# A change to a kernel

A Trainium2 kernel in raw Bass. Each change is traced through the code before it is run; then its result is given, and at the end why.

## The inputs

From the reference program:

~~~python
D_MODEL = 1024
BATCH = 1
SEQ = 1024
DEPTH = 2
DEC_BATCH = 8
DEC_SEQ = 1
PAST_LEN = 2048
PAGE_SIZE = 128
N_MIXERS = 2
HEAD_DIM = 64
RWKV_HEADS = D_MODEL // HEAD_DIM
DECAY_LORA = 64
AAA_LORA = 64
GATE_LORA = 128
N_MIX_VEC = 6
ATT_HEADS = D_MODEL // HEAD_DIM
KV_HEADS = 4
GROUP = ATT_HEADS // KV_HEADS
WINDOW = 128
ATT_BLOCK = 128
ROPE_DIM = HEAD_DIM // 4
ROPE_THETA = 500000.0
D_FF = 4 * D_MODEL
N_RWKV = (DEPTH + N_MIXERS - 1) // N_MIXERS
N_ATTN = DEPTH // N_MIXERS
NORM_EPS = 1e-6
LNX_EPS = 64e-5
N_ADA = 6
kernel_name = 'rwkv7_swa_sink_hybrid_decode_step'
~~~

The reference program's inputs, by name, type and shape:

~~~text
x_prompt: float32 [1, 1024, 1024]
x_sample: float32 [8, 1, 1024]
c_prompt: float32 [1, 1024]
c_sample: float32 [8, 1024]
state_wkv: float32 [1, 8, 16, 64, 64]
state_shift: float32 [1, 8, 1024]
cache_k: float32 [1, 8, 128, 4, 64]
cache_v: float32 [1, 8, 128, 4, 64]
norm1_g: float32 [2, 1024]
norm2_g: float32 [2, 1024]
ada_w: float32 [2, 1024, 6144]
ada_b: float32 [2, 6144]
mlp_up: float32 [2, 1024, 4096]
mlp_down: float32 [2, 4096, 1024]
final_g: float32 [1024]
rw_mix: float32 [1, 6, 1024]
rw_wr: float32 [1, 1024, 1024]
rw_wk: float32 [1, 1024, 1024]
rw_wv: float32 [1, 1024, 1024]
rw_wo: float32 [1, 1024, 1024]
rw_w0: float32 [1, 1024]
rw_w1: float32 [1, 1024, 64]
rw_w2: float32 [1, 64, 1024]
rw_a0: float32 [1, 1024]
rw_a1: float32 [1, 1024, 64]
rw_a2: float32 [1, 64, 1024]
rw_g1: float32 [1, 1024, 128]
rw_g2: float32 [1, 128, 1024]
rw_kk: float32 [1, 1024]
rw_ka: float32 [1, 1024]
rw_rk: float32 [1, 16, 64]
rw_lnx_g: float32 [1, 1024]
rw_lnx_b: float32 [1, 1024]
at_wqkv: float32 [1, 1024, 1536]
at_bqkv: float32 [1, 1536]
at_wo: float32 [1, 1024, 1024]
at_sink: float32 [1, 16]
~~~

## The kernel

This version passes the check below. Parts that the changes do not touch are left out, as marked.

~~~python
from contextlib import ExitStack, contextmanager
import numpy as np
import concourse.bass as bass
from concourse import mybir
F32 = mybir.dt.float32
F32R = mybir.dt.float32r
ALU = mybir.AluOpType
ACT = mybir.ActivationFunctionType
AX = mybir.AxisListType.X
D = 1024
DB = D // 128
SEQ = 1024
DEC = 8
NV = 1 + DEC
TOK = SEQ + DEC
NT = 3
TT = TOK // NT
# ... lines 18 to 21 left out
N_ADA = 6
# ... lines 23 to 34 left out
PARAM_AT = {}
# ... lines 36 to 38 left out
        PARAM_AT[_name] = _at
# ... lines 40 to 47 left out
def shape_constants():
# ... lines 49 to 67 left out
    inv = (np.float32(500000.0) ** (-np.arange(8, dtype=np.float32) / np.float32(8))).astype(np.float32)
# ... lines 69 to 76 left out
class Chain:
    def __init__(self, eng, sem, per=0, i=0, base=0):
        self.eng, self.sem, self.n = eng, sem, 0
        self.start = i * per + base
        self.per = per
# ... lines 82 to 85 left out
class Net:
    def semaphore(self, name):
        self.sems.append(self.nc.alloc_semaphore(name=name))
        return self.sems[-1]
@contextmanager
def stage(net):
    net.sems = []
# ... lines 93 to 95 left out
def tiles(ap, n=TT):
    return ap.rearrange("p (n t) -> p n t", t=n)
def blk(ap, i):
    return ap[:, bass.ds(i, 1), :].rearrange("p a n -> p (a n)")
def build(nc, io):
    with ExitStack() as root:
        net = Net()
        net.nc, net.io = nc, io
        def sb(name, shape, dt=F32):
            return root.enter_context(nc.sbuf_tensor(name, shape, dt))
# ... lines 106 to 111 stand in the diff
        net.scratch = scratch
        net.x_saved = scratch("x_saved", [128, DB, TOK])
        net.hx_saved = scratch("hx_saved", [128, DB, 1 + TOK])
        net.sL, net.sLm, net.sA, net.sG, net.sRt, net.sAt, net.sBt, net.sKt, net.sBS, net.sBV = (
            scratch("scr_" + n, [DB, 128, TOK]) for n in ("L", "Lm", "A", "G", "Rt", "At", "Bt", "Kt", "BS", "BV"))
        net.sM = scratch("scr_M", [NCH, DB, 128, C])
        net.sT = scratch("scr_T", [NCH, DB, 128, C])
        net.sV = scratch("scr_V", [TOK, D])
        net.sY = scratch("scr_Y", [TOK, D])
        net.sSmp = scratch("scr_Smp", [6, DEC, D])
# ... lines 122 to 149 left out
        net.X = sb("X", [128, DB, TOK])
# ... lines 151 to 179 left out
def operands(net, ctx, tag, with_weights=True):
    nc = net.nc
    net.HH = ctx.enter_context(nc.sbuf_tensor(f"{tag}_HH", [128, DB, TOK], F32R))
    net.HL = ctx.enter_context(nc.sbuf_tensor(f"{tag}_HL", [128, DB, TOK], F32R))
    if with_weights:
        weights(net, ctx, tag)
def weights(net, ctx, tag):
    nc = net.nc
    net.wraw = ctx.enter_context(nc.sbuf_tensor(f"{tag}_wraw", [128, 2, DB, 128], F32))
    net.wH = ctx.enter_context(nc.sbuf_tensor(f"{tag}_wH", [128, 2, DB, 128], F32R))
    net.wL = ctx.enter_context(nc.sbuf_tensor(f"{tag}_wL", [128, 2, DB, 128], F32R))
# ... lines 191 to 202 stand in the diff
        def sem(name):
            return net.semaphore(name)
# ... lines 205 to 224 stand in the diff
        block = ctx.enter_context(nc.Block())
        turns = [("param", None)] + [("c", i) for i in range(2)] + [("x", (t, h)) for t in range(DB) for h in range(2)] + [("xs", h) for h in range(2)]
        @block.sync
        def _(sp):
            sp.dma_start(net.const[:], io["const_small"]).then_inc(s_const, 16)
            sp.dma_start(crow[0:1, :], io["c_prompt"]).then_inc(s_c, 16)
            sp.dma_start(crow[1:NV, :], io["c_sample"]).then_inc(s_c, 16)
            sp.wait_ge(s_rows0, 1)
            for t, table in enumerate(PARAM_TABLES):
                for name, n in table:
                    at = PARAM_AT[name] - 128 * t
# ... lines 236 to 246 stand in the diff
                pool.dma_start(xrow[:, t, :], io["x_prompt"][0, t * 128:(t + 1) * 128, :]).then_inc(s_x, 16)
            pool.dma_start(xsrow[:], io["x_sample"].rearrange("b o d -> (b o) d")).then_inc(s_x, 16)
        @block.scalar
# ... lines 250 to 258 stand in the diff
                if n >= 2:
                    pe.wait_ge(s_tp_free, n - 1)
                if what == "param":
# ... lines 262 to 268 left out
                elif what == "x":
                    t, h = arg
                    pe.wait_ge(s_x, 16 * (DB + 1))
                    for q in range(4):
                        ins = pe.transpose(bank[:, q, :], xrow[:, t, (4 * h + q) * 128:(4 * h + q + 1) * 128], ident)
                else:
                    for q in range(4):
# ... lines 276 to 297 stand in the diff
            dve.tensor_tensor(crow[:], crow[:], csig[:], ALU.mult).then_inc(s_sil, 1)
            dve.wait_ge(s_sil0, 1)
            for n, (what, arg) in enumerate(turns):
                bank = tp[n % 2]
                dve.wait_ge(s_tp, n + 1)
                if what == "param":
                    dve.tensor_copy(net.param[:].rearrange("p (t n) -> p t n", t=3), bank[:, 0:3, :]).then_inc(s_tp_free, 1)
# ... lines 305 to 311 left out
                    dve.tensor_copy(net.X[:, 4 * h:4 * h + 4, t * 128:(t + 1) * 128], bank[:]).then_inc(s_tp_free, 1)
# ... lines 313 to 337 stand in the diff
class Norm:
    def __init__(self, net, ctx, tag, gain, shift, keep=None, split=True, sq=None, rs=None, ps=None):
        nc = net.nc
        self.net, self.gain, self.shift, self.keep, self.split = net, gain, shift, keep, split
        sem = lambda name: net.semaphore(f"{tag}_{name}")
        self.sq = ctx.enter_context(nc.sbuf_tensor(f"{tag}_sq", [128, 2, TOK], F32)) if sq is None else sq
        self.rs = ctx.enter_context(nc.sbuf_tensor(f"{tag}_rs", [128, TOK], F32)) if rs is None else rs
        self.ps = ctx.enter_context(nc.psum_tensor(f"{tag}_ps", [128, NT, 512], F32)) if ps is None else ps
        self.s_sq, self.s_used, self.s_sum = sem("sq"), sem("sq_used"), sem("sum")
        self.s_mean, self.s_root, self.s_rs = sem("mean"), sem("root"), sem("rs")
        self.s_xn, self.s_h, self.s_hi, self.s_lo = sem("xn"), sem("h"), sem("hi"), sem("lo")
        self.s_smp, self.s_dv = sem("smp"), sem("dv")
    def pe(self, pe):
        ones = c_(self.net, "ones")
        for b in range(DB):
            pe.wait_ge(self.s_sq, b + 1)
# ... lines 354 to 357 left out
        net = self.net
# ... lines 359 to 376 left out
        net = self.net
# ... lines 378 to 401 left out
        net = self.net
# ... lines 403 to 405 left out
class Panels:
    LOW0, DONE0 = 2, 2 * NT
    def __init__(self, net, ctx, tag, cols=128):
        nc = net.nc
        self.net, self.cols = net, cols
        sem = lambda name: net.semaphore(f"{tag}_{name}")
        self.acc = ctx.enter_context(nc.psum_tensor(f"{tag}_acc", [128, NT, 512], F32))
        self.landed = [sem("landed0"), sem("landed1")]
        self.high, self.low = sem("high"), sem("low")
        self.done, self.free = sem("acc_done"), sem("acc_free")
    def load(self, sp, p, s, src):
        sp.wait_ge(self.low, p + 1)
        sp.dma_start(self.net.wraw[:, s, :, 0:self.cols], src).then_inc(self.landed[s], 16)
    def split(self, pool, p, s, i):
        net = self.net
# ... lines 421 to 427 left out
    def multiply(self, pe, p, s, hi, lo, ready=None, free=None):
        net = self.net
# ... lines 430 to 443 left out
    def summed(self, eng, p, n):
        eng.wait_ge(self.done, p * NT + n + 1 + self.DONE0)
def panel_of(w, m):
    return w[:, bass.ds(m, 128)].rearrange("(k p) m -> p k m", p=128)
# ... lines 448 to 452 left out
        ins = dve.scalar_tensor_tensor(out=X[:, a:z], in0=pan.acc[:, n, 0:z - a], scalar=blk(gate, m)[:, 0:1], in1=X[:, a:z], op0=ALU.mult, op1=ALU.add)
# ... lines 454 to 459 left out
    nc, io = net.nc, net.io
# ... lines 461 to 464 left out
        def sb(name, shape, dt=F32):
            return ctx.enter_context(nc.sbuf_tensor(f"mlp{layer}_{name}", shape, dt))
        def sem(name):
            return net.semaphore(f"mlp{layer}_{name}")
# ... lines 469 to 472 left out
        pan = Panels(net, ctx, f"mlp{layer}p")
        s_relu, s_sqr, s_gh, s_gl, s_smp = sem("relu"), sem("sqr"), sem("gh"), sem("gl"), sem("smp")
        s_added = sem("added")
        block = ctx.enter_context(nc.Block())
# ... lines 477 to 535 left out
def row(scratch, b):
    return scratch[bass.ds(b, 1)].rearrange("a p t -> p (a t)")
def stage_norm1_rwkv(net):
    nc, io = net.nc, net.io
    with ExitStack() as ctx:
        norm = Norm(net, ctx, "rn", net.gain[:, 0], mod_part(net, 0, 0), keep=net.hx[:, :, 1:1 + TOK], split=False)
        sem = lambda name: net.semaphore(f"rn_{name}")
        srow = ctx.enter_context(nc.sbuf_tensor("shift_rows", [DEC, D], F32))
        last = ctx.enter_context(nc.sbuf_tensor("last_rows", [NV, D], F32))
        tp = [ctx.enter_context(nc.psum_tensor(f"rn_tp{i}", [128, 4, 128], F32)) for i in range(2)]
        s_in, s_tp, s_prev, s_last, s_out, s_zero = sem("in"), sem("tp"), sem("prev"), sem("last"), sem("out"), sem("zero")
        ident = c_(net, "ident")
        block = ctx.enter_context(nc.Block())
# ... lines 549 to 586 left out
    def __init__(self, net, ctx, tag, which, s_hx=None):
        self.net, self.at, self.s_hx = net, PARAM_AT["rw_mix"] + 8 * which, s_hx
        sem = lambda name: net.semaphore(f"{tag}_{name}")
        self.buf = ctx.enter_context(net.nc.sbuf_tensor(f"{tag}_xm", [128, 2, TOK], F32))
        self.s_d, self.s_xm, self.s_hi, self.s_lo = sem("d"), sem("xm"), sem("hi"), sem("lo")
    def act(self, act):
        for b in range(DB):
            act.wait_ge(self.s_xm, b + 1)
            act.activation(self.net.HH[:, b, :], self.buf[:, b % 2, :], ACT.Copy).then_inc(self.s_hi, 1)
    def dve(self, dve):
        net = self.net
# ... lines 598 to 613 left out
def stage_lora(net, which):
    nc, io = net.nc, net.io
    tag = f"lora_{which}"
    R = {"w": 64, "a": 64, "g": 128}[which]
    first, second = io[f"rw_{which}1"][0], io[f"rw_{which}2"][0]
# ... lines 619 to 621 left out
        def sb(name, shape, dt=F32):
            return ctx.enter_context(nc.sbuf_tensor(f"{tag}_{name}", shape, dt))
        def sem(name):
            return net.semaphore(f"{tag}_{name}")
        mix = Mix(net, ctx, tag, {"w": 1, "a": 4, "g": 5}[which])
        pan = Panels(net, ctx, tag, R)
# ... lines 628 to 632 left out
        ps = ctx.enter_context(nc.psum_tensor(f"{tag}_ps", [128, NT, 512], F32))
        s_w2, s_in, s_ps, s_ps_free = sem("w2"), sem("inner"), sem("ps"), sem("ps_free")
        s_out, s_dv, s_ready = sem("sig"), sem("dv"), sem("ready")
        s_stored = [sem("stored0"), sem("stored1")]
        block = ctx.enter_context(nc.Block())
# ... lines 638 to 701 left out
def stage_r(net):
    nc, io = net.nc, net.io
    with ExitStack() as ctx:
        def sb(name, shape, dt=F32):
            return ctx.enter_context(nc.sbuf_tensor(f"r_{name}", shape, dt))
        def sem(name):
            return net.semaphore(f"r_{name}")
        mix = Mix(net, ctx, "r", 0)
        pan = Panels(net, ctx, "rp")
        L, Rt = sb("L", [128, 2, TOK]), sb("Rt", [128, 2, TOK])
        s_L, s_P, s_Rt, s_st = [sem("L0"), sem("L1")], sem("P"), sem("Rt"), [sem("st0"), sem("st1")]
        block = ctx.enter_context(nc.Block())
# ... lines 714 to 743 left out
        def _(dve):
# ... lines 745 to 751 left out
            with dve.Fori(0, DB // 2) as j:
                for s in range(2):
                    dve.wait_ge(s_P, j * 2 + s + 1)
                    dve.wait_ge(s_st[s], j * 16 + 16)
                    for n in range(NT):
# ... lines 757 to 759 left out
                        ins.then_inc(pan.free, 1)
                    dve.wait_ge(pan.free, (j * 2 + s) * NT + 2 * NT)
                    dve.sem_inc(s_Rt, 1)
def stage_k(net):
    nc, io = net.nc, net.io
    with ExitStack() as ctx:
        def sb(name, shape, dt=F32):
# ... lines 767 to 780 stand in the diff
        s_M, s_Mev, s_Mst = sem("M"), sem("Mev"), sem("Mst")
# ... lines 782 to 788 stand in the diff
        DV = 8
        block = ctx.enter_context(nc.Block())
        def col(name, b):
            at = PARAM_AT[name]
            return net.param[:, bass.ds(b + at, 1)]
        @block.sync
        def _(sp):
            def body(b, s, i):
                pan.load(sp, b, s, panel_of(w, b * 128))
                sp.wait_ge(s_out, b + 1)
                sp.wait_ge(s_M, b + 1)
                sp.wait_ge(s_st[s], i * 48 + 48)
                for buf, src in ((A, net.sA), (L, net.sL), (Lm, net.sLm), (Rt, net.sRt)):
                    sp.dma_start(buf[:, s, :], row(src, b)).then_inc(s_ld[s], 16)
            around(sp, body)
        @block.gpsimd
        def _(pool):
            with pool.Fori(0, DB // 2) as j:
                for s in range(2):
# ... lines 808 to 818 stand in the diff
                pe.wait_ge(s_Mev, b + 1)
# ... lines 820 to 825 left out
            def squares(b):
# ... lines 827 to 881 stand in the diff
                for dst, src in ((net.sAt, Lm[:, s, :]), (net.sBt, A[:, s, :]), (net.sKt, am[:])):
                    act.dma_start(row(dst, b), src).then_inc(s_st[s], 16)
# ... lines 884 to 891 left out
        def _(dve):
            dve.sem_inc(pan.low, pan.LOW0)
# ... lines 894 to 900 stand in the diff
            dve.sem_inc(s_Mst, 16)
# ... lines 902 to 904 left out
            dve.tensor_scalar(omka[:], ka, -1.0, 1.0, ALU.mult, ALU.add).then_inc(s_dv, 1)
            at = CONST_AT["lt"]
            lt = net.const[:, at:at + C].unsqueeze(1).to_broadcast([128, NCH, C])
            def mask_systems(b):
# ... lines 909 to 921 stand in the diff
                ch.link(dve.tensor_scalar(k[:], k[:], col("rw_kk", b), 1024.0, ALU.mult, ALU.mult))
                if not (isinstance(b, int) and b == 0):
# ... lines 924 to 935 stand in the diff
                assert ch.n == DV
            around(dve, body)
            mask_systems(DB - 1)
def around(eng, body):
    body(0, 0, 0)
    with eng.Fori(0, DB // 2 - 1) as i:
        body(i * 2 + 1, 1, i)
        body(i * 2 + 2, 0, i + 1)
    body(DB - 1, 1, DB // 2 - 1)
def stage_v(net):
    nc, io = net.nc, net.io
    with ExitStack() as ctx:
        def sb(name, shape, dt=F32):
            return ctx.enter_context(nc.sbuf_tensor(f"v_{name}", shape, dt))
        def sem(name):
            return net.semaphore(f"v_{name}")
        with ExitStack() as mctx:
            net.hx = mctx.enter_context(nc.sbuf_tensor("hx_again", [128, DB, 1 + TOK], F32))
            s_hx = [sem(f"hx{b}") for b in range(DB)]
            mix = Mix(net, mctx, "v", 3, s_hx)
# ... lines 956 to 962 left out
        pan = Panels(net, ctx, "vp")
        v, bs = sb("v", [128, 2, TOK]), sb("bs", [128, 2, TOK])
        tok, stok = sb("tok", [128, 2, 4, 128]), sb("stok", [DEC, 128])
        Z, tmp = sb("Z", [128, 2, C * C]), sb("tmp", [128, 2, 1024])
# ... lines 967 to 972 stand in the diff
        systems = lambda t: t.rearrange("(g c) b (r s) t -> g (c b r) (s t)", g=2, r=2)
        block = ctx.enter_context(nc.Block())
        @block.sync
# ... lines 976 to 987 stand in the diff
                sp.dma_start(systems(net.sT)[g], Z[:, g, :]).then_inc(s_zst, 16)
            sp.wait_ge(s_zst, 32)
        @block.gpsimd
        def _(pool):
            def product(b, s, i):
                pool.wait_ge(s_v, b * NT + NT)
                pool.wait_ge(s_bs[s], i * 16 + 16)
                pool.tensor_tensor(bs[:, s, :], bs[:, s, :], v[:, s, :], ALU.mult).then_inc(s_bv, 1)
            def body(b, s, i):
                pan.split(pool, b, s, i)
                if not (isinstance(b, int) and b == 0):
                    product(b - 1, 1 - s, i + s - 1)
# ... lines 1000 to 1002 left out
        def _(pe):
            def turn(b, s):
                pe.wait_ge(s_v, b * NT + NT)
                for h in range(2):
                    pe.wait_ge(s_tev, b * 3 + h + 1)
                    for q in range(4):
                        t = (4 * h + q) * 128
                        ins = pe.transpose(tb[h][:, q, :], v[:, s, t:t + 128], ident)
# ... lines 1011 to 1021 stand in the diff
            def out(b):
                act.wait_ge(s_vst, b * 48 + 48)
                for h in range(2):
                    act.wait_ge(s_t, b * 3 + h + 1)
                    act.activation(tok[:, h], tb[h][:], ACT.Copy).then_inc(s_tev, 1)
                act.wait_ge(s_t, b * 3 + 3)
                act.activation(stok[:], tb[2][0:DEC, 0, :], ACT.Copy).then_inc(s_tev, 1)
# ... lines 1029 to 1031 left out
                    act.dma_start(cols[512 * h:512 * h + 512].rearrange("(q p) c -> p q c", p=128), tok[:, h]).then_inc(s_vst, 16)
                act.dma_start(cols[SEQ:TOK], stok[:]).then_inc(s_vst, 16)
# ... lines 1034 to 1040 stand in the diff
                for n in range(NT):
                    t = slice(n * TT, (n + 1) * TT)
                    pan.summed(act, b, n)
# ... lines 1044 to 1057 stand in the diff
            for s in range(2):
                act.wait_ge(s_bvst[s], 16 * (DB // 2) + 16)
        @block.vector
        def _(dve):
            dve.sem_inc(pan.low, pan.LOW0)
            dve.sem_inc(pan.done, pan.DONE0)
# ... lines 1064 to 1069 stand in the diff
            n = 0
            for s in range(1, C - 1):
                for g in range(2):
# ... lines 1073 to 1077 left out
                    dve.tensor_tensor(p, z[:, 0:s, s:s + 1].to_broadcast(shape), z[:, s:s + 1, s + 1:C].to_broadcast(shape), ALU.mult).then_inc(s_z, 1)
                    n += 1
                for g in range(2):
# ... lines 1081 to 1083 left out
                    dve.wait_ge(s_z, n - 1)
# ... lines 1085 to 1090 stand in the diff
        def sb(name, shape, dt=F32):
            return ctx.enter_context(nc.sbuf_tensor(f"step_{name}", shape, dt))
        def sem(name):
            return net.semaphore(f"step_{name}")
# ... lines 1095 to 1097 left out
        S, tmp = sb("S", [128, HD, HD]), sb("tmp", [128, HD, HD])
        sa, y = sb("sa", [128, HD]), sb("y", [128, HD])
        tb = [ctx.enter_context(nc.psum_tensor(f"step_tb{i}", [128, 4, 128], F32)) for i in range(2)]
        s_in, s_S, s_t, s_tev, s_rows, s_vec, s_dv, s_out = sem("in"), sem("S"), sem("t"), sem("tev"), sem("rows"), sem("vec"), sem("dv"), sem("out")
        ident = c_(net, "ident")
        block = ctx.enter_context(nc.Block())
# ... lines 1104 to 1135 left out
        def _(dve):
            ch = Chain(dve, s_dv)
            At, Rt, Bt, Kt, P, V = (vec[:, i, :] for i in range(6))
# ... lines 1139 to 1153 left out
def stage_scan(net):
    nc, io = net.nc, net.io
    Q = DB // 2
    BODY = 4
    with ExitStack() as ctx:
        def sb(name, shape, dt=F32):
            return ctx.enter_context(nc.sbuf_tensor(f"c_{name}", shape, dt))
        def sem(name):
            return net.semaphore(f"c_{name}")
# ... lines 1163 to 1165 left out
        V = sb("V", [128, 2, 2, DB, 128])
        G = sb("G", [128, 2, DB, 5, C])
        S, U, SA = sb("S", [128, DB, 128]), sb("U", [128, DB, 128]), sb("SA", [128, DB, 128])
# ... lines 1169 to 1179 left out
        s_T, s_Tev, s_out = sem("T"), sem("Tev"), sem("out")
        ident = c_(net, "ident")
# ... lines 1182 to 1186 left out
        block = ctx.enter_context(nc.Block())
# ... lines 1188 to 1376 left out
    def __init__(self, net, ctx, tag, w, gate):
        self.net, self.w, self.gate = net, w, gate
        self.pan = Panels(net, ctx, tag)
        self.smp = ctx.enter_context(net.nc.sbuf_tensor(f"{tag}_smp", [128, DEC], F32))
        self.s_smp = net.semaphore(f"{tag}_smp")
# ... lines 1382 to 1385 left out
    def load(self, sp, j, s):
        self.pan.load(sp, j * 2 + s, s, panel_of(self.w, j * 256 + s * 128))
# ... lines 1388 to 1391 left out
    def pe(self, pe, ready=None):
# ... lines 1393 to 1399 left out
    def dve(self, dve):
        with dve.Fori(0, DB // 2) as j:
            for s in range(2):
                m = j * 2 + s
                add_gated(dve, self.net, self.pan, m, m, self.gate, self.smp[:], self.pan.free, self.s_smp, m)
def stage_rwkv_out(net):
    nc, io = net.nc, net.io
    with ExitStack() as ctx:
        def sb(name, shape, dt=F32):
            return ctx.enter_context(nc.sbuf_tensor(f"o_{name}", shape, dt))
        def sem(name):
            return net.semaphore(f"o_{name}")
        proj = Project(net, ctx, "op", io["rw_wo"][0], mod_part(net, 0, 2))
        rows, sq = sb("rows", [128, 2, D]), sb("sq", [128, D])
# ... lines 1414 to 1418 left out
        s_var, s_dv = sem("var"), sem("dv")
        s_bg, s_aff, s_u, s_hi, s_lo = [sem("bg0"), sem("bg1")], sem("aff"), sem("u"), sem("hi"), sem("lo")
        ident = c_(net, "ident")
        TILES = SEQ // 128
        LINKS = 7
        block = ctx.enter_context(nc.Block())
# ... lines 1425 to 1431 left out
            def load(t, s, i, n):
                sp.wait_ge(s_t, t * 2 + 2)
                sp.dma_start(rows[0:n, s, :], net.sY[bass.ds(t * 128, n)]).then_inc(s_y[s], 16)
# ... lines 1435 to 1466 left out
            def body(t, s, i, n):
                act.wait_ge(s_var, t + 1)
                act.activation(var[0:n], var[0:n], ACT.Sqrt).then_inc(s_root, 1)
                for h in range(2):
                    act.wait_ge(s_t, t * 2 + h + 5)
                    act.activation(yc[:, 4 * h:4 * h + 4, bass.ds(t * 128, n)], tb[2 * s + h][:, :, 0:n], ACT.Copy).then_inc(s_tev, 1)
# ... lines 1473 to 1519 left out
    nc, io = net.nc, net.io
    with ExitStack() as ctx:
        def sb(name, shape, dt=F32):
            return ctx.enter_context(nc.sbuf_tensor(f"q_{name}", shape, dt))
        def sem(name):
            return net.semaphore(f"q_{name}")
        weights(net, ctx, "q")
        pan = Panels(net, ctx, "qp")
# ... lines 1528 to 1530 left out
        ps = ctx.enter_context(nc.psum_tensor("q_ps", [128, NT, 512], F32))
        norm = Norm(net, ctx, "qn", net.gain[:, 2], mod_part(net, 1, 0), sq=kv, rs=cos, ps=ps)
        tb = [ctx.enter_context(nc.psum_tensor(f"q_tb{i}", [128, 4, 128], F32)) for i in range(2)]
        s_ang, s_x, s_t, s_tev, s_sw, s_rot, s_dv, s_kd = sem("ang"), sem("x"), sem("t"), sem("tev"), sem("sw"), sem("rot"), sem("dv"), sem("kd")
        s_vd = sem("vd")
        ident, swap = c_(net, "ident"), c_(net, "swap")
# ... lines 1537 to 1540 left out
        block = ctx.enter_context(nc.Block())
# ... lines 1542 to 1560 left out
            def turn(v):
                pe.wait_ge(s_x, v * NT + NT)
                for n in range(3):
                    pe.wait_ge(s_tev, 3 * v + n + 1)
                    for q in range(4 if n < 2 else 1):
                        cols, t = (128, (4 * n + q) * 128) if n < 2 else (DEC, SEQ)
                        ins = pe.transpose(tb[(3 * v + n) % 2][0:cols, q, :], kv[:, v, t:t + cols], ident)
                    ins.then_inc(s_t, 1)
# ... lines 1569 to 1582 left out
            def body(b, s, i):
                pan.multiply(pe, b + 4, s, net.HH, net.HL)
                if isinstance(b, int) and b == 0:
                    partners(3, kv[:, 1, :])
                else:
                    partners(b + 3, blk(net.Q, b - 1))
# ... lines 1589 to 1649 left out
def stage_attend_samples(net):
    nc, io = net.nc, net.io
    with ExitStack() as ctx:
        def sb(name, shape, dt=F32):
            return ctx.enter_context(nc.sbuf_tensor(f"as_{name}", shape, dt))
        def sem(name):
            return net.semaphore(f"as_{name}")
# ... lines 1657 to 1659 left out
        ST, PT = sb("ST", [WIN, 128]), sb("PT", [WIN, 128])
        R = sb("R", [128, WIN + 1])
# ... lines 1662 to 1667 left out
        s_ck, s_cv, s_sink, s_zero, s_out = sem("ck"), sem("cv"), sem("sink"), sem("zero"), sem("out")
        s_t, s_tev, s_q, s_ST, s_STev, s_R, s_dv = sem("t"), sem("tev"), sem("q"), sem("ST"), sem("STev"), sem("R"), sem("dv")
        s_e, s_P, s_PT, s_PTev, s_O, s_k, s_kev = sem("e"), sem("P"), sem("PT"), sem("PTev"), sem("O"), sem("k"), sem("kev")
        s_hi = sem("hi")
        ident, ones = c_(net, "ident"), c_(net, "ones")
        LAST = SEQ // 128 - 1
        block = ctx.enter_context(nc.Block())
# ... lines 1675 to 1699 left out
            def turn(s):
                if s >= 2:
                    pe.wait_ge(s_tev, s - 1)
                for k in range(KV):
                    ins = pe.transpose(tb[s % 2][:, k, :], ck[:, s, k].rearrange("w a d -> w (a d)"), ident)
                ins.then_inc(s_t, 1)
# ... lines 1706 to 1787 left out
def stage_attend(net):
    nc, io = net.nc, net.io
    TILES = SEQ // 128
    with ExitStack() as ctx:
        def sb(name, shape, dt=F32):
            return ctx.enter_context(nc.sbuf_tensor(f"at_{name}", shape, dt))
        def sem(name):
            return net.semaphore(f"at_{name}")
        mask, sink = sb("mask", [128, 256]), sb("sink", [128, HEADS])
        S = sb("S", [128, 2, 4, 256])
# ... lines 1798 to 1805 left out
        s_t, s_tev, s_o, s_hi, s_lo, s_dv, s_dv2 = sem("t"), sem("tev"), sem("o"), sem("hi"), sem("lo"), sem("dv"), sem("dv2")
        ident = c_(net, "ident")
        block = ctx.enter_context(nc.Block())
# ... lines 1809 to 1859 left out
            def turn(t, k):
                n, first = keys(t)
                pe.wait_ge(s_P, t * KV + k + 1)
                pe.wait_ge(s_tev, t * KV + k + 1)
                for g in range(4):
                    for j in range(n):
                        ins = pe.transpose(pT[:, g, j, :], S[:, k % 2, g, j * 128:(j + 1) * 128], ident)
                ins.then_inc(s_t, 1)
# ... lines 1868 to 1965 left out
    nc, io = net.nc, net.io
# ... lines 1967 to 1969 left out
        block = ctx.enter_context(nc.Block())
# ... lines 1971 to 1977 left out
def stage_final(net):
    nc, io = net.nc, net.io
    with ExitStack() as ctx:
        y = ctx.enter_context(nc.sbuf_tensor("f_y", [128, DB, TOK], F32))
        rows = ctx.enter_context(nc.sbuf_tensor("f_rows", [128, 2, D], F32))
# ... lines 1983 to 1985 left out
        s_zero, s_t, s_tev, s_out = net.semaphore("f_zero"), net.semaphore("f_t"), net.semaphore("f_tev"), [net.semaphore("f_out0"), net.semaphore("f_out1")]
        ident = c_(net, "ident")
        TILES = SEQ // 128
        block = ctx.enter_context(nc.Block())
# ... lines 1990 to 2010 left out
            def turn(t, s, i, n):
                for h in range(2):
                    pe.wait_ge(s_tev, t * 2 + h + 1)
                    for q in range(4):
                        ins = pe.transpose(tb[2 * s + h][0:n, q, :], y[:, 4 * h + q, t * 128:t * 128 + n], ident)
                    ins.then_inc(s_t, 1)
# ... lines 2017 to 2022 left out
            def body(t, s, i, n):
                act.wait_ge(s_out[s], i * 16 + 16)
                for h in range(2):
                    act.wait_ge(s_t, t * 2 + h + 1)
                    act.activation(rows[0:n, s, h * 512:(h + 1) * 512].rearrange("p (q c) -> p q c", q=4), tb[2 * s + h][0:n], ACT.Copy).then_inc(s_tev, 1)
# ... lines 2028 to 2040 left out
    arrays, io = {}, {}
# ... lines 2042 to 2044 left out
        io[name] = nc.dram_tensor(f"in_{name}", a.shape, F32, kind="ExternalInput").ap()
# ... lines 2046 to 2052 left out
    arrays, io = layout(nc, inputs)
# ... lines 2054 to 2056 left out
~~~

## The check

Each version is built for the chip and then run in the instruction-level simulator with its race detector on. The run must end, and the outputs must be finite and agree with the reference within bounds. A version can fail by a data race, a semaphore race, a deadlock, NaN or inf, wrong values, a read of memory that it has not written, or a refusal by the build. The simulator fills memory that was never written with NaN and refuses most reads of bytes that still belong to an earlier tile.

## Change 1, to the kernel above

~~~diff
--- before.py
+++ after.py
@@ -106,6 +106,7 @@
         net.const = sb("const", [128, CONST_N])
         net.param = sb("param", [128, 3 * 128])
         net.mod = sb("mod", [128, 2 * N_ADA * DB, NV])
+        net.csil = sb("c_silu", [128, DB, 32])
         net.gain = sb("gain", [128, 5, DB, NV])
         def scratch(name, shape):
             return nc.dram_tensor(name, shape, F32).ap()
@@ -191,12 +192,61 @@
 def c_(net, name):
     at = CONST_AT[name]
     return net.const[:, at:at + dict(CONST_COLS)[name]]
+class Ada:
+    GROUP = 2048
+    PER_LAYER = N_ADA * D // GROUP
+    SLOTS = 4
+    def __init__(self, net, ctx, tag):
+        nc = net.nc
+        self.net = net
+        sem = lambda name: net.semaphore(f"{tag}_{name}")
+        self.ring = ctx.enter_context(nc.sbuf_tensor(f"{tag}_ring", [128, self.SLOTS, self.GROUP], F32))
+        self.strip = ctx.enter_context(nc.sbuf_tensor(f"{tag}_strip", [128, 512], F32))
+        self.acc = ctx.enter_context(nc.psum_tensor(f"{tag}_acc", [128, 512], F32))
+        self.accT = ctx.enter_context(nc.psum_tensor(f"{tag}_accT", [128, 4, 128], F32))
+        self.s_w = [sem(f"w{k}") for k in range(self.SLOTS)]
+        self.s_used, self.s_acc, self.s_strip, self.s_accT, self.s_mod = sem("used"), sem("acc"), sem("strip"), sem("accT"), sem("mod")
+    def load(self, sp, g, layer, column):
+        for k in range(DB):
+            sp.wait_ge(self.s_used, g * DB + k + 1)
+            w = self.net.io["ada_w"][bass.ds(layer, 1), k * 128:(k + 1) * 128, bass.ds(column, self.GROUP)]
+            sp.dma_start(self.ring[:, k % self.SLOTS, :], w.rearrange("a p n -> p (a n)")).then_inc(self.s_w[k % self.SLOTS], 16)
+    def multiply(self, pe, g):
+        pe.wait_ge(self.s_strip, g + 1)
+        for k in range(DB):
+            s = k % self.SLOTS
+            pe.wait_ge(self.s_w[s], g * 16 * (DB // self.SLOTS) + 16 * (k // self.SLOTS + 1))
+            for q in range(4):
+                ins = pe.matmul(self.acc[32 * q:32 * q + 32, :], self.net.csil[:, k, :], self.ring[:, s, 512 * q:512 * q + 512], start=(k == 0), stop=(k == DB - 1), tile_position=(0, 32 * q))
+            ins.then_inc(self.s_used, 1)
+        pe.wait_ge(self.s_used, (g + 1) * DB + self.SLOTS)
+        pe.sem_inc(self.s_acc, 1)
+    def turn(self, pe, g):
+        pe.wait_ge(self.s_strip, g + 2)
+        pe.wait_ge(self.s_mod, g + 1)
+        for r in range(4):
+            ins = pe.transpose(self.accT[:, r, :], self.strip[:, r * 128:(r + 1) * 128], c_(self.net, "ident"))
+        ins.then_inc(self.s_accT, 1)
+    def strips_out(self, act, g):
+        act.wait_ge(self.s_acc, g + 1)
+        act.activation(self.strip[:], self.acc[:], ACT.Copy).then_inc(self.s_strip, 1)
+    def turned_out(self, act, g, block):
+        act.wait_ge(self.s_accT, g + 1)
+        for q in range(4):
+            ins = act.activation(self.net.mod[:, bass.ds(block + 4 * q, 4), :], self.accT[:, :, 32 * q:32 * q + NV], ACT.Copy)
+        ins.then_inc(self.s_mod, 1)
+def add_ada_bias(dve, net, first, n, done):
+    at = PARAM_AT["ada_b"] + first
+    m = net.mod[:, first:first + n, :]
+    dve.tensor_tensor(m, m, net.param[:, at:at + n].unsqueeze(2).to_broadcast([128, n, NV]), ALU.add).then_inc(done, 1)
+def make_gain(dve, net, slot, done):
+    layer = slot // 2
+    scale = mod_part(net, layer, (1, 4)[slot % 2])
+    at = PARAM_AT[("norm1_g", "norm2_g")[slot % 2]] + DB * layer
+    g = net.param[:, at:at + DB].unsqueeze(2).to_broadcast([128, DB, NV])
+    dve.scalar_tensor_tensor(out=net.gain[:, slot], in0=scale, scalar=1.0, in1=g, op0=ALU.add, op1=ALU.mult).then_inc(done, 1)
 def stage_start(net):
     nc, io = net.nc, net.io
-    GROUP = 2048
-    groups = 2 * N_ADA * D // GROUP
-    per_layer = groups // 2
-    SLOTS = 6
     with ExitStack() as ctx:
         def sb(name, shape, dt=F32):
             return ctx.enter_context(nc.sbuf_tensor(name, shape, dt))
@@ -205,20 +255,15 @@
         rows = sb("param_rows", [128, 3, 128])
         crow = sb("c_row", [NV, D])
         csig = sb("c_sig", [NV, D])
-        csil = sb("c_silu", [128, DB, 32])
+        csil = net.csil
         xrow = sb("x_rows", [128, DB, D])
         xsrow = sb("xs_rows", [DEC, D])
-        ada_w = sb("ada_ring", [128, 8, GROUP])
-        strip = sb("ada_strip", [128, 512])
+        ada = Ada(net, ctx, "ada0")
         tp = [ctx.enter_context(nc.psum_tensor(f"tp{i}", [128, 4, 128], F32)) for i in range(2)]
-        acc = ctx.enter_context(nc.psum_tensor("ada_acc", [128, 512], F32))
-        accT = ctx.enter_context(nc.psum_tensor("ada_accT", [128, 4, 128], F32))
         s_const, s_param, s_c, s_x = sem("s_const"), sem("s_param"), sem("s_c"), sem("s_x")
-        s_w = [sem(f"s_adaw{k}") for k in range(8)]
         s_rows0 = sem("s_rows_zero")
         s_sig, s_sil, s_sil0, s_silT = sem("s_sig"), sem("s_sil"), sem("s_sil_zero"), sem("s_silT")
         s_tp, s_tp_free = sem("s_tp"), sem("s_tp_free")
-        s_acc, s_strip, s_accT, s_mod = sem("s_acc"), sem("s_strip"), sem("s_accT"), sem("s_mod")
         s_dv = sem("s_dv")
         ident = c_(net, "ident")
         n_param = 0
@@ -236,11 +281,7 @@
                     ap = io[name]
                     ap = ap.rearrange({1: "(r p) -> r p", 2: "a (r p) -> (a r) p", 3: "a b (r p) -> (a b r) p"}[len(ap.shape)], p=128) if name != "rw_rk" else ap.rearrange("a (b h) d -> (a b) (h d)", h=2)
                     sp.dma_start(rows[at:at + n, t, :], ap).then_inc(s_param, 16)
-            for l in range(2):
-                with sp.Fori(0, per_layer) as g:
-                    for k in range(8):
-                        sp.wait_ge(s_acc, g + l * per_layer + 1)
-                        sp.dma_start(ada_w[:, k, :], io["ada_w"][l, k * 128:(k + 1) * 128, bass.ds(g * GROUP, GROUP)]).then_inc(s_w[k], 16)
+            ada.load(sp, 0, 0, 0)
         @block.gpsimd
         def _(pool):
             for t in range(DB):
@@ -250,9 +291,11 @@
         def _(act):
             act.wait_ge(s_c, 32)
             nc.scalar.activation(csig[:], crow[:], ACT.Sigmoid).then_inc(s_sig, 1)
+            ada.strips_out(act, 0)
+            ada.turned_out(act, 0, 0)
         @block.tensor
         def _(pe):
-            pe.sem_inc(s_acc, 1)
+            pe.sem_inc(ada.s_used, ada.SLOTS)
             pe.wait_ge(s_const, 16)
             for n, (what, arg) in enumerate(turns):
                 bank = tp[n % 2]
@@ -276,22 +319,12 @@
                         ins = pe.transpose(bank[:, q, 0:DEC], xsrow[:, (4 * arg + q) * 128:(4 * arg + q + 1) * 128], ident[0:DEC, 0:DEC])
                 ins.then_inc(s_tp, 1)
             pe.wait_ge(s_silT, 2)
-            with pe.Fori(0, groups) as g:
-                pe.wait_ge(s_strip, g + 1)
-                for k in range(8):
-                    pe.wait_ge(s_w[k], g * 16 + 16)
-                    for q in range(4):
-                        ins = pe.matmul(acc[32 * q:32 * q + 32, :], csil[:, k, :], ada_w[:, k, 512 * q:512 * q + 512], start=(k == 0), stop=(k == 7), tile_position=(0, 32 * q))
-                ins.then_inc(s_acc, 1)
-                pe.wait_ge(s_strip, g + 2)
-                pe.wait_ge(s_mod, g + 1)
-                for r in range(4):
-                    ins = pe.transpose(accT[:, r, :], strip[:, r * 128:(r + 1) * 128], ident)
-                ins.then_inc(s_accT, 1)
+            ada.multiply(pe, 0)
+            ada.turn(pe, 0)
         @block.vector
         def _(dve):
-            dve.sem_inc(s_strip, 1)
-            dve.sem_inc(s_mod, 1)
+            dve.sem_inc(ada.s_strip, 1)
+            dve.sem_inc(ada.s_mod, 1)
             dve.memset(rows[:], 0.0).then_inc(s_rows0, 1)
             dve.memset(csil[:], 0.0).then_inc(s_sil0, 1)
             dve.wait_ge(s_sig, 1)
@@ -313,25 +346,13 @@
                 else:
                     dve.tensor_copy(net.X[:, 4 * arg:4 * arg + 4, SEQ:TOK], bank[:, :, 0:DEC]).then_inc(s_tp_free, 1)
             dve.wait_ge(s_tp_free, len(turns))
-            adab = net.param[:, PARAM_AT["ada_b"]:PARAM_AT["ada_b"] + 96]
-            with dve.Fori(0, groups) as g:
-                dve.wait_ge(s_acc, g + 2)
-                dve.tensor_copy(strip[:], acc[:]).then_inc(s_strip, 1)
-                dve.wait_ge(s_accT, g + 1)
-                dve.tensor_tensor(
-                    net.mod[:, bass.ds(g * 16, 16), :].rearrange("p (q r) v -> p q r v", r=4),
-                    accT[:].rearrange("p r (q v) -> p q r v", v=32)[:, :, :, 0:NV],
-                    adab[:, bass.ds(g * 16, 16)].rearrange("p (q r) -> p q r", r=4).unsqueeze(3).to_broadcast([128, 4, 4, NV]),
-                    ALU.add).then_inc(s_mod, 1)
-            dve.wait_ge(s_mod, groups + 1)
-            for n, (name, l, part) in enumerate([("norm1_g", 0, 1), ("norm2_g", 0, 4), ("norm1_g", 1, 1), ("norm2_g", 1, 4)]):
-                at = PARAM_AT[name] + 8 * l
-                scale = net.mod[:, (l * N_ADA + part) * DB:(l * N_ADA + part + 1) * DB, :]
-                g = net.param[:, at:at + DB].unsqueeze(2).to_broadcast([128, DB, NV])
-                dve.scalar_tensor_tensor(out=net.gain[:, n], in0=scale, scalar=1.0, in1=g, op0=ALU.add, op1=ALU.mult).then_inc(s_dv, 1)
+            dve.wait_ge(ada.s_mod, 2)
+            add_ada_bias(dve, net, 0, 2 * DB, s_dv)
+            dve.wait_ge(s_dv, 1)
+            make_gain(dve, net, 0, s_dv)
             at = PARAM_AT["final_g"]
             dve.tensor_copy(net.gain[:, 4], net.param[:, at:at + DB].unsqueeze(2).to_broadcast([128, DB, NV])).then_inc(s_dv, 1)
-            dve.wait_ge(s_dv, 5)
+            dve.wait_ge(s_dv, 3)
 def mod_part(net, layer, part):
     at = (layer * N_ADA + part) * DB
     return net.mod[:, at:at + DB, :]
@@ -767,14 +788,10 @@
             return ctx.enter_context(nc.sbuf_tensor(f"k_{name}", shape, dt))
         def sem(name):
             return net.semaphore(f"k_{name}")
-        with ExitStack() as mctx:
-            mix = Mix(net, mctx, "k", 2)
-            block = mctx.enter_context(nc.Block())
-            block.scalar(mix.act)
-            block.vector(mix.dve)
+        mix = Mix(net, ctx, "k", 2)
         pan = Panels(net, ctx, "kp")
         A, L, Lm, Rt = (sb(n, [128, 2, TOK]) for n in ("a", "L", "Lm", "Rt"))
-        k, inv, am, bs = (sb(n, [128, TOK]) for n in ("k", "inv", "am", "bs"))
+        k, sq, inv, am, bq, bs = (sb(n, [128, TOK]) for n in ("k", "sq", "inv", "am", "bq", "bs"))
         omka = sb("omka", [128, DB])
         M = sb("M", [128, NCH, C])
         pM = ctx.enter_context(nc.psum_tensor("k_pM", [128, NCH, C], F32))
@@ -782,7 +799,7 @@
         ps = ctx.enter_context(nc.psum_tensor("k_ps", [128, NT, 512], F32))
         s_ld, s_st, s_bst = [sem("ld0"), sem("ld1")], [sem("st0"), sem("st1")], sem("bst")
         s_sq, s_exp, s_ln, s_inv, s_bsev = sem("sq"), sem("exp"), sem("ln"), sem("inv"), sem("bsev")
-        s_m, s_out, s_bq, s_dv, s_ssr = sem("max"), sem("out"), sem("bonus"), sem("dv"), sem("ss_read")
+        s_m, s_out, s_bq, s_dv = sem("max"), sem("out"), sem("bonus"), sem("dv")
         s_ss, s_bsum = sem("ss"), sem("bsum")
         w = io["rw_wk"][0]
         headsum = c_(net, "headsum")
@@ -808,11 +825,11 @@
                     pan.split(pool, j * 2 + s, s, j)
         @block.tensor
         def _(pe):
-            def bonus(b):
+            def bonus(b, m):
                 pe.wait_ge(s_bq, b + 1)
-                pe.wait_ge(s_ssr, b + 1)
+                pe.wait_ge(s_m, m)
                 for n in range(NT):
-                    ins = pe.matmul(ps[:, n, 0:TT], headsum, inv[:, n * TT:(n + 1) * TT], start=True, stop=True)
+                    ins = pe.matmul(ps[:, n, 0:TT], headsum, bq[:, n * TT:(n + 1) * TT], start=True, stop=True)
                 ins.then_inc(s_bsum, 1)
             def systems_ready(b):
                 pe.wait_ge(s_out, b + 3)
@@ -827,55 +844,56 @@
                 pe.wait_ge(s_bsev, b + 1)
                 for n in range(NT):
                     pe.wait_ge(s_sq, b * NT + n + 1)
-                    ins = pe.matmul(ps[:, n, 0:TT], headsum, inv[:, n * TT:(n + 1) * TT], start=True, stop=True)
+                    ins = pe.matmul(ps[:, n, 0:TT], headsum, sq[:, n * TT:(n + 1) * TT], start=True, stop=True)
                 ins.then_inc(s_ss, 1)
             def body(b, s, i):
-                pan.multiply(pe, b, s, net.HH, net.HL)
-                if not (isinstance(b, int) and b == 0):
-                    bonus(b - 1)
+                first = isinstance(b, int) and b == 0
+                pan.multiply(pe, b, s, net.HH, net.HL, ready=(mix.s_lo, 1))
+                if not first:
                     systems_ready(b - 1)
                 squares(b)
-                if not (isinstance(b, int) and b == 0):
+                if not first:
                     systems(b - 1, 1 - s)
+                    bonus(b - 1, b + 2)
             around(pe, body)
             systems_ready(DB - 1)
-            bonus(DB - 1)
+            bonus(DB - 1, DB + 1)
             systems(DB - 1, 1)
         @block.scalar
         def _(act):
+            mix.act(act)
             def bonus_out(b):
-                act.wait_ge(s_bsum, b + 1)
+                act.wait_ge(s_bsum, b + 2)
                 act.wait_ge(s_bst, b * 16 + 16)
                 act.activation(tiles(bs[:]), ps[:, :, 0:TT], ACT.Copy).then_inc(s_bsev, 1)
-                act.wait_ge(s_bsev, b + 2)
+                act.wait_ge(s_bsev, b + 3)
                 act.dma_start(row(net.sBS, b), bs[:]).then_inc(s_bst, 16)
             def save_systems(b):
                 act.wait_ge(s_Mev, b + 2)
                 act.dma_start(net.sM[:, bass.ds(b, 1)].rearrange("c a p t -> p c (a t)"), M[:]).then_inc(s_Mst, 16)
             def body(b, s, i):
                 first = isinstance(b, int) and b == 0
+                act.wait_ge(s_m, b + 1)
+                pan.summed(act, b, NT - 1)
                 for n in range(NT):
                     t = slice(n * TT, (n + 1) * TT)
-                    pan.summed(act, b, n)
-                    if n == 0:
-                        act.wait_ge(s_out, b + 2)
-                    act.activation(k[:, t], pan.acc[:, n, 0:TT], ACT.Copy).then_inc(pan.free, 1)
-                if not first:
-                    bonus_out(b - 1)
-                act.wait_ge(pan.free, b * NT + 2 * NT)
+                    act.activation(sq[:, t], pan.acc[:, n, 0:TT], ACT.Square, scale=col("rw_kk", b)).then_inc(s_sq, 1)
+                act.wait_ge(s_out, b + 2)
                 for n in range(NT):
                     t = slice(n * TT, (n + 1) * TT)
-                    act.activation(inv[:, t], k[:, t], ACT.Square, scale=col("rw_kk", b)).then_inc(s_sq, 1)
+                    act.activation(k[:, t], pan.acc[:, n, 0:TT], ACT.Copy).then_inc(pan.free, 1)
+                act.wait_ge(s_m, b + 2)
+                act.activation(inv[:], sq[:], ACT.Ln).then_inc(s_ln, 1)
+                act.wait_ge(s_ln, b + 1)
+                act.activation(inv[:], inv[:], ACT.Exp, scale=-0.5).then_inc(s_inv, 1)
                 act.wait_ge(s_ld[s], i * 64 + 64)
                 act.activation(blk(net.pend, b), L[:, s, C - 1:SEQ:C], ACT.Exp).then_inc(s_exp, 1)
                 act.activation(blk(net.Ps, b), L[:, s, SEQ:TOK], ACT.Exp).then_inc(s_exp, 1)
                 act.wait_ge(s_exp, b * 4 + 2)
                 act.activation(L[:, s, :], L[:, s, :], ACT.Exp, scale=-1.0).then_inc(s_exp, 1)
                 act.activation(Lm[:, s, :], Lm[:, s, :], ACT.Exp).then_inc(s_exp, 1)
-                act.wait_ge(s_m, b + 1)
-                act.activation(inv[:], inv[:], ACT.Ln).then_inc(s_ln, 1)
-                act.wait_ge(s_ln, b + 1)
-                act.activation(inv[:], inv[:], ACT.Exp, scale=-0.5).then_inc(s_inv, 1)
+                if not first:
+                    bonus_out(b - 1)
                 act.wait_ge(s_out, b + 3)
                 if not first:
                     save_systems(b - 1)
@@ -894,7 +912,10 @@
             dve.sem_inc(pan.done, pan.DONE0)
             dve.sem_inc(pan.free, NT)
             dve.sem_inc(s_out, 2)
-            dve.sem_inc(s_bsev, 1)
+            dve.sem_inc(s_bsev, 2)
+            dve.sem_inc(s_m, 1)
+            dve.sem_inc(s_bsum, 1)
+            mix.dve(dve)
             dve.sem_inc(s_bst, 16)
             dve.sem_inc(s_M, 2)
             dve.sem_inc(s_Mev, 1)
@@ -909,13 +930,14 @@
                 dve.wait_ge(s_M, b + 3)
                 dve.wait_ge(s_Mst, b * 16 + 16)
                 dve.tensor_tensor(M[:], pM[:], lt, ALU.mult).then_inc(s_Mev, 1)
+            dve.wait_ge(s_dv, 1)
             def body(b, s, i):
                 ch = Chain(dve, s_dv, DV, b, 1)
                 a, e2, e1 = A[:, s, :], L[:, s, :], Lm[:, s, :]
                 dve.wait_ge(s_ss, b + 1)
-                dve.tensor_scalar(tiles(inv[:]), ps[:, :, 0:TT], 1e-24, float(2 ** 20), ALU.max, ALU.mult).then_inc(s_m, 1)
-                dve.wait_ge(s_m, b + 1)
+                dve.tensor_scalar(tiles(sq[:]), ps[:, :, 0:TT], 1e-24, float(2 ** 20), ALU.max, ALU.mult).then_inc(s_m, 1)
                 dve.wait_ge(s_ld[s], i * 64 + 64)
+                dve.wait_ge(pan.free, b * NT + 2 * NT)
                 dve.wait_ge(s_st[1 - s], (i + s) * 48 + 48)
                 ch.link(dve.tensor_scalar(am[:], a, col("rw_ka", b), omka[:, bass.ds(b, 1)], ALU.mult, ALU.add))
                 ch.link(dve.tensor_tensor(am[:], am[:], k[:], ALU.mult))
@@ -924,12 +946,12 @@
                     mask_systems(b - 1)
                 dve.wait_ge(s_inv, b + 1)
                 ch.link(dve.tensor_tensor(k[:], k[:], inv[:], ALU.mult))
-                dve.sem_inc(s_ssr, 1)
                 dve.wait_ge(s_exp, b * 4 + 4)
                 ch.link(dve.tensor_tensor(a, a, k[:], ALU.mult))
                 ch.link(dve.tensor_tensor(am[:], am[:], e2, ALU.mult))
                 ch.link(dve.tensor_tensor(a, a, e2, ALU.mult))
-                dve.scalar_tensor_tensor(out=inv[:], in0=Rt[:, s, :], scalar=col("rw_rk", b), in1=am[:], op0=ALU.mult, op1=ALU.mult).then_inc(s_bq, 1)
+                dve.wait_ge(s_bsum, b + 1)
+                dve.scalar_tensor_tensor(out=bq[:], in0=Rt[:, s, :], scalar=col("rw_rk", b), in1=am[:], op0=ALU.mult, op1=ALU.mult).then_inc(s_bq, 1)
                 ch.link(dve.scalar_tensor_tensor(out=e1, in0=k[:], scalar=-1.0, in1=e1, op0=ALU.mult, op1=ALU.mult))
                 dve.wait_ge(s_bq, b + 1)
                 dve.sem_inc(s_out, 1)
@@ -967,6 +989,11 @@
         tb = [ctx.enter_context(nc.psum_tensor(f"v_tb{i}", [128, 4, 128], F32)) for i in range(3)]
         s_bs, s_v, s_bv, s_bvst = [sem("bs0"), sem("bs1")], sem("v"), sem("bv"), [sem("bvst0"), sem("bvst1")]
         s_t, s_tev, s_vst, s_M, s_z, s_diag, s_zst = sem("t"), sem("tev"), sem("vst"), sem("M"), sem("z"), sem("diag"), sem("zst")
+        ada = Ada(net, ctx, "ada1")
+        s_mod = sem("mod")
+        A0 = 2
+        G0 = 1
+        NG = 2 * Ada.PER_LAYER - G0
         ident = c_(net, "ident")
         w = io["rw_wv"][0]
         half = NCH // 2
@@ -976,12 +1003,21 @@
         def _(sp):
             for g in range(2):
                 sp.dma_start(Z[:, g, :], systems(net.sM)[g]).then_inc(s_M, 16)
-            with sp.Fori(0, DB // 2) as j:
+            def body(b, s, i, ada_from=None):
+                sp.wait_ge(s_bvst[s], i * 16 + 16)
+                sp.dma_start(bs[:, s, :], row(net.sBS, b)).then_inc(s_bs[s], 16)
+                if not (isinstance(b, int) and b == DB - 1):
+                    pan.load(sp, b + 1, 1 - s, panel_of(w, b * 128 + 128))
+                if ada_from:
+                    ada.load(sp, b - A0, *ada_from)
+            pan.load(sp, 0, 0, panel_of(w, 0))
+            for b in range(A0):
+                body(b, b, 0)
+            with sp.Fori(1, DB // 2 - 1) as i:
                 for s in range(2):
-                    b = j * 2 + s
-                    pan.load(sp, b, s, panel_of(w, b * 128))
-                    sp.wait_ge(s_bvst[s], j * 16 + 16)
-                    sp.dma_start(bs[:, s, :], row(net.sBS, b)).then_inc(s_bs[s], 16)
+                    body(i * 2 + s, s, i, (i - 1, (1 + s) * Ada.GROUP))
+            body(DB - 2, 0, DB // 2 - 1, (1, 0))
+            body(DB - 1, 1, DB // 2 - 1)
             for g in range(2):
                 sp.wait_ge(s_z, 4 * (C - 2) - 1 + g)
                 sp.wait_ge(s_diag, 1)
@@ -1011,11 +1047,22 @@
                     ins.then_inc(s_t, 1)
                 pe.wait_ge(s_tev, b * 3 + 3)
                 pe.transpose(tb[2][0:DEC, 0, :], v[:, s, SEQ:TOK], ident).then_inc(s_t, 1)
-            def body(b, s, i):
+            def body(b, s, with_ada=False):
                 pan.multiply(pe, b, s, net.HH, net.HL)
+                if with_ada:
+                    ada.multiply(pe, b - A0)
                 if not (isinstance(b, int) and b == 0):
                     turn(b - 1, 1 - s)
-            around(pe, body)
+                if with_ada:
+                    ada.turn(pe, b - A0)
+            pe.sem_inc(ada.s_used, ada.SLOTS)
+            for b in range(A0):
+                body(b, b)
+            with pe.Fori(1, DB // 2 - 1) as i:
+                for s in range(2):
+                    body(i * 2 + s, s, True)
+            body(DB - 2, 0, True)
+            body(DB - 1, 1)
             turn(DB - 1, 1)
         @block.scalar
         def _(act):
@@ -1034,7 +1081,7 @@
             def product_out(b, s):
                 act.wait_ge(s_bv, b + 1)
                 act.dma_start(row(net.sBV, b), bs[:, s, :]).then_inc(s_bvst[s], 16)
-            def body(b, s, i):
+            def body(b, s, i, ada_to=None):
                 if not (isinstance(b, int) and b < 2):
                     act.wait_ge(s_bv, b - 1)
                     act.wait_ge(s_t, b * 3 - 3)
@@ -1044,14 +1091,20 @@
                     act.activation(v[:, s, t], pan.acc[:, n, 0:TT], ACT.Copy).then_inc(s_v, 1)
                 act.wait_ge(s_v, b * NT + NT)
                 act.sem_inc(pan.free, NT)
+                if ada_to is not None:
+                    ada.strips_out(act, b - A0)
                 if not (isinstance(b, int) and b == 0):
                     out(b - 1)
                     product_out(b - 1, 1 - s)
-            body(0, 0, 0)
-            body(1, 1, 0)
-            with act.Fori(1, DB // 2) as i:
-                body(i * 2, 0, i)
-                body(i * 2 + 1, 1, i)
+                if ada_to is not None:
+                    ada.turned_out(act, b - A0, ada_to)
+            for b in range(A0):
+                body(b, b, 0)
+            with act.Fori(1, DB // 2 - 1) as i:
+                for s in range(2):
+                    body(i * 2 + s, s, i, (i - 1) * N_ADA * DB + (1 + s) * 2 * DB)
+            body(DB - 2, 0, DB // 2 - 1, N_ADA * DB)
+            body(DB - 1, 1, DB // 2 - 1)
             out(DB - 1)
             product_out(DB - 1, 1)
             act.wait_ge(s_vst, DB * 48 + 48)
@@ -1064,6 +1117,8 @@
             dve.sem_inc(pan.free, NT)
             dve.sem_inc(s_tev, 3)
             dve.sem_inc(s_vst, 48)
+            dve.sem_inc(ada.s_strip, 1)
+            dve.sem_inc(ada.s_mod, 1)
             for s in range(2):
                 dve.sem_inc(s_bvst[s], 16)
             dve.wait_ge(s_M, 32)
@@ -1085,6 +1140,12 @@
                     dve.tensor_tensor(z[:, 0:s, s + 1:C], z[:, 0:s, s + 1:C], p, ALU.add).then_inc(s_z, 1)
                     n += 1
             dve.memset(Z[:, :, 0:C * C:C + 1], 1.0).then_inc(s_diag, 1)
+            dve.wait_ge(ada.s_mod, NG + 1)
+            add_ada_bias(dve, net, G0 * 2 * DB, NG * 2 * DB, s_mod)
+            dve.wait_ge(s_mod, 1)
+            for slot in range(1, 4):
+                make_gain(dve, net, slot, s_mod)
+            dve.wait_ge(s_mod, 4)
 def stage_samples(net):
     nc, io = net.nc, net.io
     with ExitStack() as ctx:
~~~

### Trace

1. The diff by hunk.
- Root: `net.csil` [128, 8, 32] moves to whole-kernel SBUF.
- New class `Ada`: ring of 4 slots x 2048, strip, two PSUM banks, semaphores `s_w[4]`, `s_used`, `s_acc`, `s_strip`, `s_accT`, `s_mod`.
- `stage_start`: twelve looped groups become one group (g=0); bias add and gain slot 0 only.
- `stage_k`: Mix shares the block with the panels; `sq` and `bq` are new; `ps` is handed over through `s_m`, `s_bsum`, `s_bsev`; `s_ssr` goes.
- `stage_v`: groups 1 to 5 ride on panels b=2..6; at the end, bias and gains 1 to 3.

2. How many groups are there? `PER_LAYER = 6*1024//2048 = 3`, so 6 in all, where the old code had `groups = 2*6*1024//2048 = 6`. G0=1, NG=5. In stage_v, i=1 gives b=2 (layer 0, column 2048) and b=3 (0, 4096); i=2 gives b=4 (layer 1, 2048) and b=5 (1, 4096); b=6 gives (1, 0). `Fori(1, 3)` gives i=1,2. Blocks: i=1, s=0: 16; s=1: 32; i=2: 48+16=64 and 80; b=6: 48. Blocks 16..95 are all covered, and each agrees with its column (column 2048 = 16 blocks of 128).

3. Layout of a group. Matmul q writes partitions 32q..32q+31 and 512 columns. Transpose r gives accT[:, r, 32q+v], the column 512q+128r+p, block 4q+r. `turned_out` copies `accT[:, :, 32q:32q+9]` ([128,4,9]) into `mod[block+4q .. +4]`, the same map as the removed add. The stationary `csil` has 32 columns, which fits the column tile.

4. Ada semaphores in stage_start. `s_used` starts at 4. Load k waits `k+1`: k=0..3 pass at 4; k=4 needs 5, one matmul group. `multiply` waits `s_strip >= 1` (seeded 1), `s_w[s] >= 16*(k//4+1)`: 16, then 32. A slot's second load is issued only after `s_used >= k+1`, hence after its first consumer, so counts do not mix. At the end `s_used >= 8+4 = 12`, then `s_acc` becomes 1. `strips_out(0)` waits 1 and sets strip to 2. `turn` waits strip 2, `s_mod >= 1` (seeded). accT 1; `turned_out` waits 1 and sets `s_mod` to 2; DVE waits 2. Four activations come before one increment on the last: ScalarE is strict FIFO, and the same engine's completion in order is the convention that other code also uses (`ins.then_inc` after several). The bias add covers first 16 blocks; `s_dv` 1, gain slot 0 reads mod part 1 (blocks 8..15), `s_dv` 2, final gain 3, wait 3.

5. In stage_v, g = b-2 = 0..4. Load wait `g*8+k+1`: at g=0 seeded 4; at g=1, k=0 needs 9: 4+5, slot 0's k=4 consumption. Consumer wait is `g*32 + 16*(k//4+1)`, right for two loads a group. `s_used` after g: `(g+1)*8+4`. `s_strip` wait g+1, seeded 1; g=1 multiply needs 2, made by strips_out(0). `s_mod` ends at 6 and DVE waits NG+1 = 6. The acc overwrite in g=1 is behind strip's evacuation; strip's overwrite by `strips_out(g+1)` waits `s_acc`, whose PE issue follows `turn(g)` in program order; but are those transposes done? `turned_out(g)` on act waits `s_accT`, and act runs it before `strips_out(g+1)`. Closed.

6. Stage_v deadlock? SP order per body: the bs load waits `s_bvst[s]`, then panel b+1, then ada rows. `pan.load(b+1)` waits `low >= b+2`; LOW0 is 2, and at b+1 the wait means the split of b-1 is done, without need of the PE beyond b-1. The bs load at b=2 waits `s_bvst[0] >= 32`, i.e. product_out(0), which act performs in body(1), after v of b=1. Pool's product(0) is in Pool body(1) after split of 1; panel 1 was loaded in SP body(0). So that closes. At b=3: `s_bvst[1] >= 32` requires product_out(1), in act body(2), placed after `strips_out(0)`, which needs ada.multiply(0) whose loads SP issued in body(2). Pool's product(1) is in Pool body(2), after the split of 2, loaded in SP body(1). PE body(2) multiply, ada multiply, turn(1) needing `s_tev >= 6`: turn(1) h=0 waits `3+0+1 = 4`, the wait after the h loop waits 6; out(0) gave 6 in total with the seed 3. Act body(2) waits `s_t >= 3`. Fine. Act `strips_out` waits `s_acc` from before turn(1), while out(1) follows. No cycle.

7. Act reuses in `body(b)`: `ada_to` is an expression of a loop register for `bass.ds(block + 4*q, 4)`, with `block = (i-1)*48+(1+s)*32//...`: `(1+s)*2*8` = 16 or 32. `if ada_from:` is a nonempty tuple, true. `bass.ds(layer, 1)` takes i-1. In stage_start, layer 0 is an int.

8. PSUM in stage_v: vp_acc 3 banks, tb 3 banks, ada 2 banks: 8. In stage_start tp 2 + 2. In stage_k: acc 3, ps 3, and pM [128, NCH, C] with NCH*C: Z's [128, C*C] per half and SEQ=1024 suggest 1024 floats, 2 banks; 8, unchanged.

9. SBUF in stage_v: Ada adds ring 4*2048*4 = 32768 and strip 2048, 34816 bytes. Stage_k adds sq and bq, 2*4128 = 8256, and Mix's xm 8256 that used to be freed first. Whole-kernel csil adds 1024. In stage_k the larger tensors are: A, L, Lm, Rt 4*8256 = 33024; six at 4128 = 24768; M 4096; xm 8256; wraw, wH, wL 3*8192 = 24576; HH, HL 2*33024 = 66048; X 33024 if not spilled, hx about 33056. These sum to 226848 bytes, above about 208 KiB = 212992, but `x_saved` and `hx_saved` exist, so X may be spilled; whether it lies in SBUF during this stage is in left-out lines. Without X: 193824, plus const, param 1536, mod 96*9*4 = 3456, gain 1440, csil 1024: 201280 and const, pend, Ps. The total cannot be formed from the printed lines.

10. Stage_k `ps` handover. squares(b) waits `s_bsev >= b+1`, seeded 2. For b=0, 1 passes; for b=1, 2 passes on the seed: is `ps` safe then? squares(1) follows only the read of squares(0) by DVE and no bonus has yet been written: bonus(0) comes after squares(1). PE squares(1) needs `s_m` ordering: it waits `s_sq >= 4`, and act's squares of b=1 follow `s_m >= 2`, which is DVE's max of b=0 (seed 1). Closed. bonus(0, m=3) waits `s_m >= 3`, the max of b=1. squares(2) waits `s_bsev >= 3`, bonus_out(0) done. bonus_out(0) waits `s_bsum >= 2` with seed 1, then `s_bsev >= 3` before its DMA. At the end bonus(7, 9): `s_m` = 1+8 = 9. Closed.

11. `bq` overwritten by DVE body(b) after `s_bsum >= b+1`: b=1 needs 2, bonus(0) read. `sq` overwritten by act body(b+1) Square: waits `s_m >= b+2`, but PE's squares(b) reading is behind that. Act's own Ln reading sq of b was completed before Exp (`s_ln`). `inv` overwritten by Ln(b+1): DVE's read in link 4 of b is ahead of `s_out` b+3, and act waits `s_out >= b+3` for b+1's copies. `k` likewise. DVE reads k after `pan.free >= b*3+6`.

12. Deadlock in stage_k: act body(1) bonus_out(0) waits bonus(0), issued on PE after systems(0,...) which needs `s_Mev >= 1` seeded and `s_M`-side data; systems_ready(0) waits `s_out >= 3`. bonus(0) needs max(1), done by DVE body(1) start. DVE body(1) then waits `s_exp`, `s_inv` from act before bonus_out; mask_systems(0) waits systems(0). `s_st[1-s]` for b=1 waits `48*2`? i=0, s=1: (0+1)*48+48 = 96 on st[0], act's stores of body(0). Act's exps of b=1 precede bonus_out. `s_bsum >= 2` at DVE b=1 needs bonus(0), on PE earlier. No cycle. Last bonus_out(7): after the loop, in left-out lines.

13. Mix within one block: `multiply(..., ready=(mix.s_lo, 1))` waits presumably per k; its low parts come from DVE, `s_lo` b+1. HH is written by act before, and mix.dve runs before DVE's omka, which waits? `dve.wait_ge(s_dv, 1)` is added after the omka op; the Chain base is 1. The seeds `s_bst`, `s_M`, `s_Mev` and `s_Mst` now come after mix.dve, only later in time. SP's `s_out >= 1` is seeded before.

14. Readers of mod and gain between stages. Gain slots 1 to 3 and mod parts 2.. are first used by rwkv_out (part 2), mlp and attention, after stage_v; norm1_rwkv uses gain 0 and part 0 (blocks 0..7). `add_ada_bias(…, 16, 80)` takes param rows from `ada_b`+16. make_gain's parts 4, 1, 4 are right. `s_mod` in stage_v: 1, then three gains, wait 4.

15. Names in stage_v: `sem("mod")` gives `v_mod`, Ada's gives `ada1_mod`. Does anything reuse csil's bytes? It is root now. The riskiest access is the `ps` handover in stage_k between bonus, squares and the seeded `s_bsev`, closed by `pe.wait_ge(s_m, m)` and `act.wait_ge(s_m, b + 1)`. Space in stage_k and stage_v is the remaining uncertainty; the forecast is that the version runs to agreement.

Verdict before the run: it passes the check (chance of passing: 70 in 100).

### Result

The version failed with a data race.

~~~text
PsumBankConflict: PSUM bank conflict (core 0): PE WRITE(k_ps) and the earlier Activation READ(k_ps) both use PSUM bank 5, partitions 0-31, and nothing orders them: the earlier instruction is Activation instruction #296 and engine PE is only synchronized with Activation instructions through #295.
Prior Instruction I-3006 : ACT Activation wait:S[k_bst]>=112 out=[dt.float32@k_bs_set:[[1032, 128], [1, 1032]]] in=[dt.float32@k_ps_set:[[1536, 128], [512, 3], [1, 344]], 0, 1, 0] func=ActivationFunctionType.Copy  update:S[k_bsev]++1
Current Instruction I-2742 :  PE Matmult wait:S[k_max]>=9 out=[dt.float32@k_ps_set:[[1536, 128], [1, 344]]] in=[dt.float32@k_bq_set:[[1032, 128], [1, 344]], dt.float32@const_set+256:[[704, 128], [1, 128]]] start_tensor_calc=True stop_tensor_calc=True tile_size=(128, 128) tile_position=(0, 0) 
~~~

## Trying a fix

The Activation read waits for `k_bst` >= 112 = 6*16+16, so it is `bonus_out(6)`; the PE write reads `k_bq`, waits for `k_max` >= 9 and comes after that read of what `bonus(6, 9)` wrote, so it is the closing `bonus(DB - 1, DB + 1)`. With `s_bsev` seeded 2, `squares(b)` at `b + 1` covers only `bonus_out` through b-2; seeded 1, it covered b-1. In the loop that suffices, since `bonus(b - 1, b + 2)` follows `squares(b)`. No `squares(8)` precedes the last bonus: `squares(7)` waits for 8, thus `bonus_out(5)`. `s_m` and `s_bq` come from DVE and do not follow `bonus_out(6)`. Step 10 checked only `s_m` there. PE needs `s_bsev` >= 2+7 = 9 immediately before that call; restoring the seed 1 would make `squares(1)` wait for `bonus_out(0)` before `bonus(0)` is issued.

~~~diff
--- before.py
+++ after.py
@@ -858,4 +858,5 @@
             around(pe, body)
             systems_ready(DB - 1)
+            pe.wait_ge(s_bsev, DB + 1)
             bonus(DB - 1, DB + 1)
             systems(DB - 1, 1)
~~~

The ninth count of `s_bsev` comes from `bonus_out(6)` itself, so the last write to `ps` follows its read. No cycle arises: `bonus_out(6)` needs `bonus(6, 9)`, issued earlier on PE, and nothing of `bonus(7)`. The tenth count, from `bonus_out(7)`, follows the new wait. No space is added. The remaining risk is `stage_v`, which runs later and may hide a second fault; its ring, strip and PSUM counts close on the printed lines. Chance of passing: 83 in 100.

The patched version passed the check.

The run confirms that the added wait removes the conflict and that the later stages pass; the patched version was not run on a chip. It cures the fault, and the change stays whole. `systems(DB - 1, 1)` now also queues behind the wait, though it could be issued before wait and bonus. Another place is `bonus` itself, with `pe.wait_ge(s_bsev, b + 2)`, which in the loop adds nothing to `squares`.

## Why change 1 failed

The rule comes from the message: a TensorE write and a ScalarE read in one PSUM bank, in the same 32-partition quadrant, must be ordered, here the write after the earlier read. The Trainium skill's PSUM page says that such a pair raises a collision and spoils the read, so on a chip the copy could come out wrong if the two overlap (not run). Before the change, `squares(DB - 1)` itself waited for the last copy ahead of the closing bonus.

The trace in hindsight. Step 10 went wrong. It checked the loop's handover through `s_bsev`, then closed the tail with "At the end bonus(7, 9): `s_m` = 1+8 = 9. Closed." It assumed that the maximum of panel 7 frees `ps`. That maximum is only the read of what `squares(7)` wrote; `bonus(6, 9)` writes `ps` again after it, and `bonus_out(6)` reads that.

The printed order shows it: `bonus_out(b - 1)` now follows the Square, Ln and Exp activations in the scalar body. In the kernel before the change it preceded the Square and the Ln and Exp that lead to `s_inv`, and `dve.sem_inc(s_ssr, 1)` followed that wait, so `pe.wait_ge(s_ssr, b + 1)` gave a second order on top of the seed of `s_bsev`. The change took away both. Step 15 repeats the error by naming this very handover as closed by `pe.wait_ge(s_m, m)`. Step 1 also miscounts: six looped groups became one, as step 2 finds.

To carry over. When a PSUM buffer alternates between two uses and a loop turn's own wait guards the next write, recheck the write peeled off after the loop: every earlier reader of the buffer needs an order before it, above all a reader moved later on its engine.
